# A change to a kernel

A Trainium2 kernel in Tile. Each change is traced through the code before it is run; then its result is given, and at the end why.

## The inputs

From the reference program:

~~~python
D_MODEL = 1024
BATCH = 1
SEQ = 512
DEPTH = 2
GRID_W = 64
CTX_LEN = 256
NORM_EPS = 1e-6
N_MOD = 6
POOL_WINDOWS = (2, 4, 8, 16)
POOL_GROUP = 64
POOL_WIDTH = POOL_GROUP * len(POOL_WINDOWS)
N_HEADS = 8
N_KV_HEADS = 2
HEAD_DIM = 64
Q_PER_KV = N_HEADS // N_KV_HEADS
ATTN_WIDTH = N_HEADS * HEAD_DIM
KV_WIDTH = N_KV_HEADS * HEAD_DIM
Q_BLOCK = 128
ROPE_THETA = 10000.0
HG_HEADS = 4
HG_DK = 64
HG_DV = 64
HG_WIDTH = HG_HEADS * HG_DK
HG_CHUNK = 16
D_FF = ((8 * D_MODEL + 3 * 256 - 1) // (3 * 256)) * 256
IN_SIZES = (POOL_WIDTH,
            ATTN_WIDTH, KV_WIDTH, KV_WIDTH,
            HG_WIDTH, HG_WIDTH,
            HG_WIDTH, HG_WIDTH,
            HG_WIDTH,
            D_MODEL, D_MODEL, D_MODEL)
IN_WIDTH = sum(IN_SIZES)
IN_SPLITS = tuple(int(s) for s in np.cumsum(IN_SIZES)[:-1])
kernel_name = "hybrid_pool_gqa_hgrn2_dit_trunk"
_drawn_inputs = setup_inputs
def setup_inputs(seed: int = 0) -> dict:
    key = jax.random.key(seed)
    ks = jax.random.split(key, 24)
    f32 = jnp.float32
    nrm = lambda k, shape, s: jax.random.normal(k, shape, f32) * s
    return {
        'x': nrm(ks[0], (BATCH, SEQ, D_MODEL), 1.0),
        'c': nrm(ks[1], (BATCH, D_MODEL), 1.0),
        'ctx': nrm(ks[2], (BATCH, CTX_LEN, D_MODEL), 1.0),
        'c_ctx': nrm(ks[3], (D_MODEL,), 1.0),
        'w_ada': nrm(ks[4], (DEPTH, D_MODEL, N_MOD * D_MODEL), 0.5 * D_MODEL ** -0.5),
        'b_ada': nrm(ks[5], (DEPTH, N_MOD * D_MODEL), 0.01),
        'norm1_w': 1.0 + nrm(ks[6], (DEPTH, D_MODEL), 0.02),
        'w_in': nrm(ks[7], (DEPTH, D_MODEL, IN_WIDTH), D_MODEL ** -0.5),
        'pool_w': nrm(ks[8], (DEPTH, len(POOL_WINDOWS), POOL_GROUP, POOL_GROUP), POOL_GROUP ** -0.5),
        'pool_scale': 1.0 + nrm(ks[9], (DEPTH, POOL_WIDTH), 0.1),
        'q_norm_w': 1.0 + nrm(ks[10], (DEPTH, HEAD_DIM), 0.02),
        'k_norm_w': 1.0 + nrm(ks[11], (DEPTH, HEAD_DIM), 0.02),
        'hg_lb_logits': nrm(ks[12], (DEPTH, 2, HG_WIDTH), 0.5),
        'hg_norm_w': 1.0 + nrm(ks[13], (DEPTH, HG_DV), 0.02),
        'w_branch_pool': nrm(ks[14], (DEPTH, POOL_WIDTH, D_MODEL), POOL_WIDTH ** -0.5),
        'w_branch_attn': nrm(ks[15], (DEPTH, ATTN_WIDTH, D_MODEL), ATTN_WIDTH ** -0.5),
        'w_branch_hg': nrm(ks[16], (DEPTH, HG_WIDTH, D_MODEL), HG_WIDTH ** -0.5),
        'w_out': nrm(ks[17], (DEPTH, D_MODEL, D_MODEL), D_MODEL ** -0.5),
        'norm2_w': 1.0 + nrm(ks[18], (DEPTH, D_MODEL), 0.02),
        'w_ffn_in': nrm(ks[19], (DEPTH, D_MODEL, 2 * D_FF), D_MODEL ** -0.5),
        'w_ffn_out': nrm(ks[20], (DEPTH, D_FF, D_MODEL), D_FF ** -0.5),
    }
def setup_inputs(seed=0):
    import zlib
    import numpy as np
    out = dict(_drawn_inputs(seed))
    spreads = {}
    factors = {'ctx': 5.298,
     'b_ada': 3.652,
     'norm1_w': 6.532,
     'pool_scale': 2.673,
     'q_norm_w': 8.0,
     'k_norm_w': 8.0,
     'hg_norm_w': 8.0,
     'norm2_w': 6.79}
    for name, (base, spread) in spreads.items():
        noise = np.random.default_rng([zlib.crc32(name.encode()), seed]).standard_normal(out[name].shape)
        drawn = base * np.exp(spread * noise) if base else spread * noise
        out[name] = jnp.asarray(drawn.astype(out[name].dtype))
    for name, factor in factors.items():
        out[name] = (out[name] * factor).astype(out[name].dtype)
    return out
~~~

## The kernel

This version passes the check below. Parts that the changes do not touch are left out, as marked.

~~~python
from contextlib import ExitStack
import concourse.bass as bass
import concourse.tile as tile
from concourse import mybir
from concourse._compat import with_exitstack
F32 = mybir.dt.float32
F32R = mybir.dt.float32r
I32 = mybir.dt.int32
U8 = mybir.dt.uint8
AF = mybir.ActivationFunctionType
ALU = mybir.AluOpType
AX = mybir.AxisListType
PSUM = bass.MemoryType.PSUM
P = 128
SEQ = 512
CTX = 256
TOK = SEQ + CTX
D = 1024
KD = D // P
DEPTH = 2
NH = 8
NKV = 2
HD = 64
D_FF = 2816
NF = D_FF // P
FPARTS = ((0, 8), (8, 7), (15, 7))
EPS = 1e-6
LAT = (0, SEQ)
CT = (SEQ, TOK)
N_CM = 34
# ... lines 31 to 40 stand in the diff
def K(k):
    return C.get(f"{k}@{LAYER[0]}", C[k])
POOL_WINDOWS = (2, 4, 8, 16)
def view(t, p0, n, off, dims):
    a = t[:]
    ps = a.ap[0][0]
# ... lines 47 to 52 left out
def trunk_kernel(ctx: ExitStack, tc: tile.TileContext, io):
    nc = tc.nc
    cst = ctx.enter_context(tc.tile_pool(name="cst", bufs=1))
    pg = ctx.enter_context(tc.tile_pool(name="pg", bufs=NG))
    pw = ctx.enter_context(tc.tile_pool(name="pw", bufs=1))
    pt = ctx.enter_context(tc.tile_pool(name="pt", bufs=1))
    ps = ctx.enter_context(tc.tile_pool(name="ps", bufs=1, space=PSUM))
    dr = ctx.enter_context(tc.tile_pool(name="dr", bufs=1, space=bass.MemoryType.DRAM))
    def gt(name, shape=(P, 2, TOK), dtype=F32):
        return pg.tile(list(shape), dtype, tag="G", name=name)
    def t2(name, n, dtype=F32):
        return pt.tile([P, n], dtype, tag="t2", name=name, bufs=K("t2"), padded_shape=[P, 512])
    def t3(name):
        return pt.tile([P, TOK], F32, tag="t3", name=name, bufs=K("t3"))
    def gate_tile(name, n=TOK):
        return pt.tile([P, n], F32, tag="gate", name=name, bufs=3, padded_shape=[P, TOK + 32])
    def pd(name):
        return ps.tile([P, 512], F32, tag="d", name=name, bufs=2)
    def pm(name):
        return ps.tile([P, 1024], F32, tag="m", name=name, bufs=2)
    def px(k, name):
# ... lines 74 to 82 stand in the diff
    cs = cst.tile([P, KD, 2], F32, name="cs")
# ... lines 84 to 99 stand in the diff
        mstage = pg.tile([P, 7, P], F32, tag="G", name="mstage", padded_shape=[P, 12, P])
        nc.gpsimd.dma_start(mstage, io["masks"])
        nc.vector.tensor_copy(masks, mstage)
        for name, shape in (
            ("rcos", [P, 4, HD]),
# ... lines 105 to 112 stand in the diff
        t = pt.tile([P, n], F32, tag="rs_t", name="rs_t", bufs=3)
        nc.vector.tensor_scalar(x, ss, scale, EPS, ALU.mult, ALU.add)
        nc.vector.tensor_scalar(y, x.bitcast(I32), 1, None, ALU.logical_shift_right)
        nc.vector.tensor_scalar(y, y, -1.0, float(0x5F3759DF), ALU.mult, ALU.add)
        yf = y.bitcast(F32)
        for _ in range(3):
            nc.vector.scalar_tensor_tensor(t, yf, -0.5, yf, ALU.mult, ALU.mult)
            nc.vector.tensor_tensor(t, t, x, ALU.mult)
            nc.vector.scalar_tensor_tensor(yf, t, 1.5, yf, ALU.add, ALU.mult)
        return yf
    def ada_chunk(l, c, nvec):
        rt = pt.tile([P, 32 * nvec], F32, tag="ada_r", name="ada_r", bufs=2, padded_shape=[P, 64])
        for g in range(4):
            acc = pt.tile([P, nvec * 256], F32, tag="acc", name="acc", bufs=1, padded_shape=[P, 512])
            acc = acc.rearrange("p (v c) -> p v c", v=nvec)
            for kh in range(4):
                w = pw.tile([P, 2, 256], F32, tag="wr", name="wa", bufs=NWR)
                nc.sync.dma_start(w, io["w_ada"][l, 4 * c + g][:, kh * 512 : (kh + 1) * 512])
                for k in range(2):
                    kk = 2 * kh + k
# ... lines 133 to 142 left out
            tp = t2("ada_t", nvec * 256)
# ... lines 144 to 170 left out
    def tick(us):
        if ada_jobs:
            ada_time[0] += us
            while ada_jobs and ada_time[0] >= K("ada"):
                ada_time[0] -= K("ada")
                if next(ada_jobs[0], True):
                    ada_jobs.pop(0)
    def ada_drain(n):
        while len(ada_jobs) > n:
            run(ada_jobs.pop(0))
    ada = [cst.tile([P, 2, 48], F32, tag=f"ada{l}", name=f"ada{l}") for l in range(DEPTH)]
    amul = [cst.tile([P, 2, 2, KD], F32, tag=f"amul{l}", name=f"amul{l}") for l in range(DEPTH)]
    def modmul(l, n, nvec):
        sc = 8 if n == 0 else 32
        nc.vector.scalar_tensor_tensor(
            amul[l][:, n, 0:nvec, :],
            ada[l][:, 0:nvec, sc : sc + 8],
            1.0,
            normw[:, l, n, :].unsqueeze(1).to_broadcast([P, nvec, KD]),
            ALU.add,
            ALU.mult,
# ... lines 192 to 198 stand in the diff
        nt = w // P
        acc = pt.tile([P, 256], F32, tag="nacc", name="nacc", bufs=3)
        for d in range(KD):
            if d >= KD - ntail:
                yield
            if d == 0:
                nc.scalar.activation(acc, xsl(x, d, a, b), AF.Square)
            else:
                sq = pt.tile([P, 256], F32, tag="tq", name="nsq", bufs=K("tq"))
                nc.scalar.activation(sq, xsl(x, d, a, b), AF.Square)
                nc.vector.tensor_tensor(acc, acc, sq, ALU.add)
        yield
        ss = pm("nrm_t")[:, 0:nt]
        for j in range(nt):
            nc.tensor.matmul(
                ss[:, j : j + 1], acc[:, j * P : (j + 1) * P], ones, start=True, stop=True
# ... lines 215 to 228 stand in the diff
                r[:, j : j + 1].to_broadcast([P, P]),
                ident,
                start=True,
                stop=True,
# ... lines 233 to 248 stand in the diff
            for d in range(KD):
                shift(h[d][:, 0, a:b], h[d][:, 1, a:b], ts[d], ada[l][:, v, sh + d : sh + d + 1])
    def shift(hi, lo, t, sh):
        nc.scalar.activation(hi, t, AF.Identity, bias=sh)
        nc.vector.scalar_tensor_tensor(lo, t, sh, hi.bitcast(F32), ALU.add, ALU.subtract)
    def split(hi, lo, src, eng=None):
        nc.scalar.copy(hi, src)
        (eng or nc.vector).tensor_tensor(lo, src, hi.bitcast(F32), ALU.subtract)
    nld = [0]
    def pool_lo():
        k = K("wlq" if wide[0] else "wlp")
        return k and nld[0] % k == 0
    def load_w(src, kc, ncol=P):
        pad = [P, 1024 // ncol, ncol]
        hp = pad[1] // 2
        hi = pw.tile([P, kc, ncol], F32R, tag="wh", name="wh", bufs=3, padded_shape=pad)
        lo = pw.tile([P, kc, ncol], F32R, tag="wl", name="wl", bufs=3, padded_shape=pad)
        for k in range(0, kc, hp):
            n = min(hp, kc - k)
            raw = pw.tile([P, n, ncol], F32, tag="wr", name="wr", bufs=NWR, padded_shape=[P, hp, ncol])
            nc.sync.dma_start(raw, src[:, k * ncol : (k + n) * ncol])
# ... lines 270 to 273 left out
    def dgroup(wts, acts, grp, evac, ticks=True):
        s, e = grp
        wide[1] += 1
        o = (po if wide[0] and wide[1] % 2 else pd)("dn")
        nk = len(wts)
        for i, (w, a) in enumerate(zip(wts, acts)):
            for j in range(3):
                nc.tensor.matmul(
                    o[:, : e - s],
                    w[1] if j == 2 else w[0],
                    (a[1] if j == 1 else a[0])[:, s:e],
                    start=(i == 0 and j == 0),
                    stop=(i == nk - 1 and j == 2),
                )
        evac(o[:, : e - s], s, e)
        if ticks:
            tick((e - s) * nk * 3 / 2400)
    def E(c):
        return nc.gpsimd if c == "p" else nc.vector
# ... lines 293 to 303 stand in the diff
                st[0] += c
    def chain(*gens):
        for g in gens:
            yield from g
    def dense_g(wts, acts, groups, evac):
        for g in groups:
            dgroup(wts, acts, g, evac)
# ... lines 311 to 317 stand in the diff
        def advance():
            for n in list(pend):
                if next(n, 0) == 0:
                    pend.remove(n)
        for n in norms:
            next(n)
        for g, n in zip(groups, norms):
            for wts, acts, ev in tail:
                dgroup(wts, acts, g, ev, False)
# ... lines 327 to 335 stand in the diff
                if g in jg:
                    dgroup(wts, acts, g, ev, False)
                    advance()
    def wk(hl, n):
        return [(hl[0][:, k], hl[1][:, k]) for k in range(n)]
    def ak(tiles):
        return [(t[:, 0], t[:, 1]) for t in tiles]
    lbs = cst.tile([P, 2, 4], F32, name="lbs")
    def lower_bounds():
        lbl = pt.tile([P, DEPTH, 4], F32, tag="tq", name="lb", bufs=K("tq"), padded_shape=[P, DEPTH, P])
        nc.gpsimd.dma_start(lbl, io["lb"])
        m = pt.tile([P, 4], F32, tag="lbm", name="lbm")
        e = pt.tile([P, 2, 4], F32, tag="lbe", name="lbe")
        s = pt.tile([P, 4], F32, tag="lbsum", name="lbsum")
        nc.vector.tensor_tensor(m, lbl[:, 0], lbl[:, 1], ALU.max)
        nc.vector.tensor_tensor(e, lbl, m.unsqueeze(1).to_broadcast([P, 2, 4]), ALU.subtract)
        nc.scalar.activation(e, e, AF.Exp)
        nc.vector.tensor_tensor(s, e[:, 0], e[:, 1], ALU.add)
# ... lines 354 to 384 stand in the diff
            tp[:, 0:16].rearrange("p (j v) -> p v j", v=2),
            b_ada[:, 0, sl].unsqueeze(1).to_broadcast([P, 2, 8]),
            ALU.add,
        )
        if c:
            modmul(0, 0, 2)
    def layer(l, x, carry):
        LAYER[0] = l
        last = l == DEPTH - 1
        qgroups = [LAT] if last else [CT, LAT]
        agroups = [CT, LAT]
        halves = [(0, 256), (256, SEQ)]
        thirds = [CT] + halves
        two = halves if last else thirds
        qtok = SEQ if last else TOK
        nqt = qtok // P
        h = [gt(f"h{l}_{d}", dtype=F32R) for d in range(KD)]
        ha = ak(h)
        qkn = cst.tile([P, 2, HD], F32, tag="qkn", name="qkn")
# ... lines 404 to 410 stand in the diff
            f2 = gt("f2")
            jobs = []
            for dirn in range(2):
                def ev(o, s, e, dirn=dirn):
                    lb = lbs[:, 0, 2 * dirn + j : 2 * dirn + j + 1]
                    ol = lbs[:, 1, 2 * dirn + j : 2 * dirn + j + 1]
                    f = f2[:, 1 - dirn, s:e]
                    k = k2[:, dirn, s:e]
                    nc.scalar.activation(f, o, AF.Sigmoid)
                    nc.scalar.activation(k, o, AF.Sigmoid, scale=-1.0)
# ... lines 421 to 432 stand in the diff
        def hg_proj_g(j, res):
            yield from chain(*(dense_g(*jb) for jb in hg_proj(j, res)))
        chunk_sets = [(0, 4)] if last else [(0, 4), (4, 2)]
        def hg_mix(j, qd, q2, k2, f2):
            at = gt("at", [P, 2, 6, P])
            for lev in range(8):
                m = 1 << (lev - 1) if lev else 0
                if lev:
                    km = t3("km")
                    nc.scalar.copy(
                        km[:, :qtok].rearrange("p (b q i) -> p b q i", q=2, i=m),
                        view(k2, 0, P, 0, [[2 * m, qtok // (2 * m)], [TOK + m, 2], [1, m]]),
                    )
                for c0, cn in chunk_sets:
                    o = pm("lv")
                    for c in range(c0, c0 + cn):
# ... lines 449 to 461 left out
                    src = o.rearrange("p (h c t) -> p h c t", h=2, c=4)[:, :, :cn]
                    dst = at[:, :, c0 : c0 + cn]
                    if lev:
                        mk = masks[:, lev - 1].unsqueeze(1).unsqueeze(1).to_broadcast([P, 2, cn, P])
                        nc.vector.copy_predicated(dst, mk, src)
                    else:
                        nc.scalar.copy(dst, src)
                    yield 0.5
# ... lines 470 to 472 left out
                nq2 = qtok // (2 * m)
                oq = view(q2, 0, P, 0, [[2 * m, nq2], [TOK + m, 2], [1, m]])
                iq = view(f2, 0, P, m, [[2 * m, nq2], [TOK - m, 2], [0, m]])
                E(K("oq")).tensor_tensor(oq, oq, iq, ALU.mult)
                for a, pa in ((0, 1), (1, 0)):
                    ok = view(k2, 0, P, a * (TOK + m), [[2 * m, nb2], [1, m]])
                    ik = view(f2, 0, P, pa * TOK + pa * m, [[2 * m, nb2], [0, m]])
                    E(K(f"ok{a}")).tensor_tensor(ok, ok, ik, ALU.mult)
                pv = view(f2, 0, P, 0, [[TOK, 2], [2 * m, nb2]])
                pv1 = view(f2, 0, P, m, [[TOK, 2], [2 * m, nb2]])
                E(K("f2")).tensor_tensor(pv, pv, pv1, ALU.mult)
# ... lines 484 to 492 stand in the diff
                    for c in range(c0, c0 + cn):
                        oo = (a * 4 + c - c0) * P
                        nc.tensor.transpose(o[:, oo : oo + P], k2[:, a, c * P : (c + 1) * P], ident)
# ... lines 496 to 501 stand in the diff
                        oo = (a * 4 + c - c0) * P
                        nc.tensor.matmul(
                            u[:, oo : oo + P],
                            kt[:, a, c],
                            hv[:, c, j * P : (j + 1) * P],
# ... lines 507 to 509 left out
                        us[a, c] = (u, oo)
                yield 1.5
                for a, order in ((0, (4, 5, 0, 1, 2, 3)), (1, (5, 4, 3, 2, 1, 0))):
                    for i in range(5):
                        c, cnext = order[i], order[i + 1]
                        if not c0 <= c < c0 + cn:
                            continue
                        u_, oo = us[a, c]
                        for hh in range(2):
                            r = slice(64 * hh, 64 * hh + 64)
                            src = u_[r, oo + 64 * hh : oo + 64 * hh + 64]
                            dst = st[r, a, cnext, r]
# ... lines 522 to 528 left out
            for c0, cn in chunk_sets:
                w = cn * P
                o = po("hgo")
                for c in range(c0, c0 + cn):
                    oo = slice((c - c0) * P, (c - c0 + 1) * P)
                    first = True
                    for a in range(2):
                        if (a, c) in ((0, 4), (1, 5)):
                            continue
                        nc.tensor.matmul(
                            o[:, oo],
                            st[:, a, c],
                            q2[:, 1 - a, c * P : (c + 1) * P],
                            start=first,
                            stop=False,
                        )
                        first = False
                    for hh in range(2):
                        nc.tensor.matmul(
                            o[64 * hh : 64 * hh + 64, oo],
                            hv[:, c, j * P + 64 * hh : j * P + 64 * hh + 64],
                            at[:, hh, c],
                            start=False,
# ... lines 552 to 589 stand in the diff
                sg = t2("sg", 512)
                nc.scalar.activation(sg[:, : e - s], o, AF.Silu)
                dst = hg32[0][:, j, s:e]
                nc.vector.tensor_tensor(dst, dst, sg[:, : e - s], ALU.mult)
            yield from dense_g(wk(cm(6 + j), KD), ha, qgroups, ev)
        def tm_weights(i):
            out = []
            for kp in range(2):
                hl = load_w(io["w_tm"][l, i, kp], 4, 256)
                out += [(hl[0][:, k], hl[1][:, k]) for k in range(4)]
            return out
        def tm(wts, t):
            o = pd("tm")
            for k in range(KD):
                for jj in range(3):
                    lhs = h[k][:, 1 if jj == 1 else 0, t * P : (t + 1) * P]
                    nc.tensor.matmul(
                        o[:, :256],
                        lhs,
                        wts[k][1 if jj == 2 else 0],
# ... lines 610 to 613 left out
        def qk_norm(o, nh, t, which):
            w = nh * HD
            n = f"qk{which}"
            sq = pt.tile([P, w], F32, tag="tq", name="qsq", bufs=K("tq"), padded_shape=[P, 256])
            nc.scalar.activation(sq, o, AF.Square)
            ss = pt.tile([P, nh], F32, tag=n + "ss", name="qss", bufs=2)
# ... lines 620 to 642 left out
        def tm_hv():
            wts = tm_weights(0)
            for t in (4, 5, 0, 1, 2, 3):
                o = tm(wts, t)
                nc.scalar.copy(hv[:, t], o[:, 0:256])
                yield 4.4
        def tm_kv():
            wts = tm_weights(1)
            for t in (4, 5, 0, 1, 2, 3):
                o = tm(wts, t)
                vv = o[:, 128:256].rearrange("p (g k) -> p g k", g=NKV)
                nc.scalar.copy(vhl[:, t, :, 0:HD], vv)
                nc.vector.tensor_tensor(
                    vhl[:, t, :, HD:P], vv, vhl[:, t, :, 0:HD].bitcast(F32), ALU.subtract
                )
                kv = qk_norm(o[:, 0:128], NKV, t, 1)
                kh = pt.tile([P, NKV, 2, 2, HD], F32R, tag="kh", name="kh", bufs=K("kh"))
                bc = kv.unsqueeze(2).to_broadcast([P, NKV, 2, HD])
                nc.scalar.copy(kh[:, :, 0], bc)
                nc.vector.tensor_tensor(kh[:, :, 1], bc, kh[:, :, 0].bitcast(F32), ALU.subtract)
                tp = px(K("trt"), "ktr")
                for g in range(NKV):
                    for a in range(2):
                        oo = (2 * g + a) * P
                        nc.tensor.transpose(
                            tp[:, oo : oo + P],
                            kh[:, g, a].rearrange("p d k -> p (d k)").bitcast(F32),
                            ident,
                        )
                for g in range(NKV):
                    nc.scalar.copy(
                        kab[g][:, :, t * P : (t + 1) * P],
                        tp[:, g * 256 : g * 256 + 256].rearrange("p (a t) -> p a t", a=2),
                    )
                yield 4.9
        def tm_q(hq):
            qt.extend([gt(f"qt{2 * hq + i}", [P, 2, TOK], F32R) for i in range(2)])
            wts = tm_weights(2 + hq)
            for t in range(nqt):
                o = tm(wts, t)
                q = qk_norm(o[:, :256], NH // 2, t, 0)
                qh = pt.tile([P, NH // 2, 2, HD], F32R, tag="kh", name="qh", bufs=K("kh"))
                split(qh[:, :, 0], qh[:, :, 1], q)
                tp = px(K("trt"), "qtr")
                for hd in range(NH // 2):
                    nc.tensor.transpose(
                        tp[:, hd * P : (hd + 1) * P],
                        qh[:, hd].rearrange("p d k -> p (d k)").bitcast(F32),
                        ident,
                    )
                for i in range(2):
                    nc.scalar.copy(
                        qt[2 * hq + i][:, :, t * P : (t + 1) * P],
                        tp[:, i * 256 : (i + 1) * 256].rearrange("p (a t) -> p a t", a=2),
                    )
                yield 4.9
# ... lines 699 to 708 left out
        def attn_pair(i):
# ... lines 710 to 712 left out
            for hh in range(2):
# ... lines 714 to 717 left out
                for t0, nt, k0, nk in units:
                    nkeys = nk * P
                    pts = [gt("ptp", [P, 2, 3, 256], F32R) for _ in range((nk + 2) // 3)]
                    for t in range(t0, t0 + nt):
# ... lines 722 to 743 left out
                        se = K("scale")[ntile[0] % len(K("scale"))]
# ... lines 745 to 749 left out
                        for b, k1 in enumerate(range(0, nk, 3)):
                            kn = min(3, nk - k1)
                            nptr[0] += 1
                            tp = px(K("ptt")[nptr[0] % len(K("ptt"))], "ptr")
# ... lines 754 to 777 left out
                    dst = a32[r, t0 * P : t0 * P + w]
# ... lines 779 to 781 left out
        def pool_tile(n_):
            return pg.tile([P, TOK + 32], F32, tag="G", name=n_, padded_shape=[P, 2 * TOK])
        segs = [(LAT, 0)] if last else [(LAT, 0), (CT, SEQ + 16)]
        pus = []
        def pool_proj(j):
            u = gate_tile("pu", TOK + 32)
            for (s, e), off in segs:
                nc.gpsimd.memset(u[:, off : off + 8], 0.0)
                nc.gpsimd.memset(u[:, off + 8 + e - s : off + 16 + e - s], 0.0)
            offs = dict((s, off) for (s, _), off in segs)
            pus.append(u)
            yield from dense_g(
                wk(cm(8 + j), KD), ha, qgroups,
                lambda o, s, e: nc.scalar.copy(u[:, offs[s] + 8 : offs[s] + 8 + e - s], o),
            )
        def pool_branch():
# ... lines 798 to 800 left out
            for j in range(2):
# ... lines 802 to 807 left out
                def sh(dst, src, a, b, rows, margin):
                    E(K("pb")).tensor_tensor(
                        dst[rows, margin : n - margin],
                        src[rows, margin + a : n - margin + a],
                        src[rows, margin + b : n - margin + b],
                        ALU.add,
                    )
                sh(sa, u, -1, 0, lo, 1)
                if j == 0:
                    E(K("pb")).tensor_copy(sb[0:64, 8 : n - 8], sa[0:64, 8 : n - 8])
# ... lines 818 to 821 left out
                    E(K("pb")).tensor_copy(sb[0:64, 8 : n - 8], sa[0:64, 8 : n - 8])
                    sh(sb, sa, -4, 4, hi, 8)
                for (s, e), off in segs:
                    ii = slice(off + 8, off + 8 + e - s)
                    E(K("pb")).tensor_scalar(
                        sb[:, off + 16 : off + e - s],
                        sb[:, off + 16 : off + e - s],
                        prc[:, j, 0:1],
                        None,
                        ALU.mult,
                    )
                    for p_, c_ in ((off + 8, 1), (off + e - s, 9)):
                        E(K("pb")).tensor_tensor(
                            sb[:, p_ : p_ + 8], sb[:, p_ : p_ + 8], prc[:, j, c_ : c_ + 8], ALU.mult
                        )
                    E(K("pb")).tensor_tensor(sb[:, ii], sb[:, ii], u[:, ii], ALU.subtract)
# ... lines 838 to 841 left out
                    nc.scalar.activation(
                        sa[:, ii], o[:, : e - s], AF.Copy, scale=pscale[:, l, j : j + 1]
                    )
                    split(out[:, 0, s:e], out[:, 1, s:e], sa[:, ii], E(K("sp")))
                outs.append(out)
            return outs
        def gate(d, b, raw, out, tag="gate"):
            if tag == "t3":
                sg = t3("gate")
            else:
                sg = gate_tile("gate")
            out.append(sg)
            f = AF.Identity if raw else AF.Sigmoid
            yield from dense_g(
                wk(cm(10 + 3 * d + b), KD), ha, qgroups,
                lambda o, s, e: nc.scalar.activation(sg[:, s:e], o, f),
# ... lines 858 to 880 stand in the diff
                nc.gpsimd.dma_start(xs[:, 2 * i : 2 * i + 2, :], x[i][:, :, :SEQ])
# ... lines 882 to 898 stand in the diff
            split(hgo[j][:, 0, :qtok], hgo[j][:, 1, :qtok], hg32[0][:, j, :qtok], E(K("sp")))
        attn_split((2, 3))
        pouts = pool_branch()
        bacts = [ak(pouts), ak(ao), ak(hgo)]
        y = []
        y32 = []
        def y_split(d, s, e):
            if d == len(y):
                y.append(gt(f"y{d}", dtype=F32R))
            split(y[d][:, 0, s:e], y[d][:, 1, s:e], y32[d // 2][:, d % 2, s:e])
        for d in range(KD):
            gates = early
            if d == 1 and not last:
                ada_jobs.extend(
# ... lines 913 to 915 left out
            if d:
                gates = []
                for b in range(3):
                    run(gate(d, b, False, gates))
            wb = wk(load_w(io["w_br"][l, d], KD), KD)
            br = []
            for b, (k0, kn) in ((2, (6, 2)), (1, (2, 4)), (0, (0, 2))):
# ... lines 923 to 925 left out
                def ev(o, s, e, sg=sg):
# ... lines 927 to 938 left out
                E(K("ysum")[0]).tensor_tensor(yd, gates[0][:, s:e], gates[1][:, s:e], ALU.add)
                E(K("ysum")[1]).tensor_tensor(yd, yd, gates[2][:, s:e], ALU.add)
# ... lines 941 to 951 left out
        def resid(x, d, gcol):
            def ev(o, s, e):
# ... lines 954 to 966 left out
        first = [(ld(), acts, ev) for ld, acts, ev in wo[:3]]
# ... lines 968 to 974 left out
        h2 = [gt(f"h2{l}_{d}", dtype=F32R) for d in range(KD)]
        h2a = ak(h2)
        def ffn_jobs(f0, fn, g):
            jobs = []
# ... lines 979 to 992 left out
        for f0, fn in FPARTS:
            g = []
            if f0 == 0:
                jobs = []
# ... lines 997 to 1000 left out
                jobs = jobs[3:]
            else:
                jobs = ffn_jobs(f0, fn, g)
# ... lines 1004 to 1006 left out
            def ldo(d):
                src = io["w_f2"][l, f0 * KD * P * P + d * fn * P * P :][: fn * P * P]
                return wk(load_w(src.rearrange("(p c) -> p c", p=P), fn), fn)
            def evo(d):
                r = resid(x, d, 40)
                def ev(o, s, e):
# ... lines 1013 to 1017 left out
            if f0 + fn == NF and not last:
                carry = out_jobs[5:]
# ... lines 1020 to 1027 left out
    x, carry = xt, []
    for l in range(DEPTH):
        x, carry = layer(l, x, carry)
def _consts():
# ... lines 1032 to 1052 left out
    c["rsin"] = np.ascontiguousarray(sin.reshape(4, P, HD).transpose(1, 0, 2))
    rc = np.zeros((P, 2, 17), f)
    for gi, w in enumerate(POOL_WINDOWS):
# ... lines 1056 to 1058 left out
        rc[64 * (gi % 2) : 64 * (gi % 2) + 64, gi // 2] = np.concatenate([[f(1) / f(w)], r[:8], r[-8:]])[None]
    c["prc"] = rc
    return c
def _layout(inp):
    import numpy as np
    def ct(w, kt):
        l, k, n = w.shape
        return w.reshape(l, kt, P, n // P, P).transpose(0, 3, 2, 1, 4).reshape(l, n // P, P, kt * P)
    a = {}
    xx = np.concatenate([inp["x"][0], inp["ctx"][0]], 0)
    a["xT"] = xx.T.reshape(KD, P, TOK).transpose(1, 0, 2)
    a["cvec"] = np.stack([inp["c"][0], inp["c_ctx"]], -1).reshape(KD, P, 2).transpose(1, 0, 2)
    a["b_ada"] = inp["b_ada"].reshape(DEPTH, 48, P).transpose(2, 0, 1)
    a["normw"] = np.stack([inp["norm1_w"], inp["norm2_w"]], 1).reshape(DEPTH, 2, KD, P).transpose(3, 0, 1, 2)
# ... lines 1073 to 1078 stand in the diff
    for j in range(2):
        order += [zf + j, zb + j, hq + j]
    order += [hg, hg + 1, po, po + 1]
    for d in range(KD):
        order += [gp + d, gp + 8 + d, gp + 16 + d]
    a["w_cm"] = wi[:, order]
    w = inp["w_in"]
    tm = np.stack([w[:, :, c : c + 256] for c in (1280, 768, 256, 512)], 1)
    a["w_tm"] = tm.reshape(DEPTH, 4, 2, 4, P, 256).transpose(0, 1, 2, 4, 3, 5).reshape(DEPTH, 4, 2, P, 1024)
    a["w_br"] = ct(np.concatenate([inp["w_branch_pool"], inp["w_branch_attn"], inp["w_branch_hg"]], 1), KD)
    a["w_o"] = ct(inp["w_out"], KD)
    f1 = ct(inp["w_ffn_in"], KD)
    a["w_f1"] = f1[:, [i + NF * b for i in range(NF) for b in range(2)]]
    w2 = inp["w_ffn_out"]
    a["w_f2"] = np.concatenate(
        [ct(w2[:, f0 * P : (f0 + fn) * P], fn).reshape(DEPTH, -1) for f0, fn in FPARTS], 1
    )
    pw = np.zeros((DEPTH, 2, P, P), np.float32)
    for gi in range(4):
        r = slice(64 * (gi % 2), 64 * (gi % 2) + 64)
# ... lines 1099 to 1106 left out
def kernel(**inputs):
# ... lines 1108 to 1112 left out
    io = {
        k: nc.dram_tensor(k + "_dram", v.shape, mybir.dt.from_np(v.dtype), kind="ExternalInput").ap()
        for k, v in arrays.items()
    }
    io["out"] = nc.dram_tensor("out_dram", (P, KD, SEQ), F32, kind="ExternalOutput").ap()
# ... lines 1118 to 1122 left out
~~~

## The check

Each version is built for the chip and then run in the instruction-level simulator with its race detector on. The run must end, and the outputs must be finite and agree with the reference within bounds. A version can fail by a data race, a semaphore race, a deadlock, NaN or inf, wrong values, a read of memory that it has not written, or a refusal by the build. The simulator fills memory that was never written with NaN and refuses most reads of bytes that still belong to an earlier tile. Tile gives a tile its slot at its first write; tiles of one tag take their slots in the order in which the code first writes them, while other ready work may be reordered; a deadlock over slots is found when the kernel is built. The race detector takes semaphore waits and drains, with what follows from them, as order. Queue order serves between TensorE's matmuls and transposes, except in the row-tile case below; on another engine it does not order a compute instruction's write after an earlier compute instruction's read, whatever the distance. It also counts as data races, when nothing orders them, two engines on one PSUM bank and 32-partition quadrant, reads included; two matmuls from different row tiles of one tiling mode into one bank and quadrant; and two Pool instructions in which different Q7 cores both read or both write the same 16 partitions, the cores being counted from each operand's start partition. A wait on an engine's compute instruction covers its earlier compute instructions. Most reads of SBUF or PSUM bytes last written under another tensor's name are refused, padding included.

## Change 1, to the kernel above

~~~diff
--- before.py
+++ after.py
@@ -31,10 +31,11 @@
 NG = 21
 NWR = 4
 C = dict(
+    tail=0, hgc="v",
     scale="vap", wlp=2, rope="vvvvv", oq="p", ok0="p", ok1="v", f2="v",
     w1=92.0, w2=40.0, w3=34.0, w4=18.0, m1=15.0, m2=15.0, a3=70.0, a4=70.0,
     order1="vk1", order2="q0", order3="q1", t3=4, tq=3, t2=2, nm=6, kh=2,
-    trt="t", ptt="t", pvt="t", pb="v", sp="v", ysum="vv", ada=4.4, hgt="t", lvb=2, wlq=0, kmv="a", eg=3, ndn=0,
+    trt="t", ptt="t", pvt="t", pb="v", sp="v", ysum="vv", ada=4.4, hgt="t", lvb=2, wlq=0, kmv="a", eg=3, o1="vkj", ORD=("q0", "Q1", "pP", "ttt"), f1=1.0, f2s=1.0, f3=1.0, f4=1.0, h1=0, h2=0, h3=0, h4=0,
 )
 C.update({"ysum": "pv", "w3@1": 28, "w2@1": 50, "pb@0": "p", "w4@1": 24, "ok1@1": "p"})
 LAYER = [0]
@@ -74,9 +75,9 @@
         return {"t": po, "d": pd, "m": pm}[k](name)
     def po(name):
         return ps.tile([P, 512], F32, tag="t", name=name, bufs=2)
-    def const(name, shape, dtype=F32):
+    def const(name, shape, dtype=F32, eng=None):
         t = cst.tile(list(shape), dtype, tag=name, name=name)
-        nc.gpsimd.dma_start(t, io[name])
+        (eng or nc.gpsimd).dma_start(t, io[name])
         return t
     cvec = cst.tile([P, KD, 2], F32, tag="cvec", name="cvec")
     nc.sync.dma_start(cvec, io["cvec"])
@@ -84,16 +85,20 @@
     nc.scalar.activation(cs, cvec, AF.Silu)
     ones = cst.tile([P, 1], F32, name="ones")
     nc.vector.memset(ones, 1.0)
+    halfsel = cst.tile([P, 2], F32, name="halfsel")
+    nc.vector.memset(halfsel, 0.0)
+    nc.vector.memset(halfsel[0:64, 0:1], 1.0)
+    nc.vector.memset(halfsel[64:P, 1:2], 1.0)
     xt = []
     for i in range(KD // 2):
-        t = gt(f"x0_{i}")
-        nc.sync.dma_start(t, io["xT"][:, 2 * i : 2 * i + 2, :])
-        xt.append(t)
+        xt.append(gt(f"x0_{i}"))
+    def load_x(s, e):
+        for i, t in enumerate(xt):
+            nc.sync.dma_start(t[:, :, s:e], io["xT"][:, 2 * i : 2 * i + 2, s:e])
+    load_x(*CT)
     ident = const("ident", [P, P])
     b_ada = const("b_ada", [P, DEPTH, 48])
     normw = const("normw", [P, DEPTH, 2, KD])
-    hgn = const("hgn", [P, DEPTH])
-    pscale = const("pscale", [P, DEPTH, 2])
     masks = cst.tile([P, 7, P], U8, name="masks_u8")
     late = {}
     def load_late():
@@ -105,8 +110,10 @@
             ("rsin", [P, 4, HD]),
             ("prc", [P, 2, 17]),
             ("sel", [P, P]),
+            ("hgn", [P, DEPTH]),
+            ("pscale", [P, DEPTH, 2]),
         ):
-            late[name] = const(name, shape)
+            late[name] = const(name, shape, eng=nc.sync)
     def rsqrt(ss, n, scale):
         x = pt.tile([P, n], F32, tag="rs_x", name="rs_x", bufs=3)
         y = pt.tile([P, n], I32, tag="rs_y", name="rs_y", bufs=3)
@@ -192,7 +199,6 @@
         )
     def xsl(x, d, a, b):
         return x[d // 2][:, d % 2, a:b]
-    rbs = []
     def norm(l, n, x, h, grp, ntail):
         a, b = grp
         w = b - a
@@ -215,14 +221,7 @@
             )
         r = rsqrt(ss, nt, 1.0 / D)
         yield
-        first = ntail == 0
-        if not first:
-            rb = pm("nrm_b")[:, 0:256]
-        else:
-            if not rbs:
-                big = pm("nrm_b")
-                rbs.extend(big[:, i : i + 256] for i in (512, 256, 0))
-            rb = rbs.pop()
+        rb = pm("nrm_b")[:, 0:256]
         for j in range(nt):
             nc.tensor.matmul(
                 rb[:, j * P : (j + 1) * P],
@@ -233,16 +232,18 @@
             )
         v = 1 if a >= SEQ else 0
         sh = 0 if n == 0 else 24
+        first = l == 0 and n == 0 and v
         ts = []
+        if first:
+            yield
         for d in range(KD):
             xd = xsl(x, d, a, b)
             t = xd if first else pt.tile([P, w], F32, tag="tq", name="nt", bufs=K("tq"), padded_shape=[P, 256])
+            ts.append(t)
             nc.vector.scalar_tensor_tensor(
                 t, xd, amul[l][:, n, v, d : d + 1], rb[:, :w], ALU.mult, ALU.mult
             )
-            if first:
-                ts.append(t)
-            else:
+            if not first:
                 shift(h[d][:, 0, a:b], h[d][:, 1, a:b], t, ada[l][:, v, sh + d : sh + d + 1])
         if first:
             yield
@@ -293,11 +294,15 @@
     def run(gen):
         for _ in gen:
             pass
-    def weave(*streams):
-        live = [[0.0, total, gen] for gen, total in streams]
+    def weave(*streams, hp=0):
+        live = [[0.0, total, gen, i == 0] for i, (gen, total) in enumerate(streams)]
         while live:
             st = min(live, key=lambda s: s[0] / s[1])
-            c = next(st[2], None)
+            if st[3] and hp:
+                with tc.high_priority(hp):
+                    c = next(st[2], None)
+            else:
+                c = next(st[2], None)
             if c is None:
                 live.remove(st)
             else:
@@ -311,7 +316,7 @@
             yield (g[1] - g[0]) * len(wts) * 3 / 2400
     def dense(wts, acts, groups, evac):
         run(dense_g(wts, acts, groups, evac))
-    def boundary(tail, head, norm_of, groups, hooks=()):
+    def boundary(tail, head, norm_of, groups):
         tail = [(ld(), acts, ev) for ld, acts, ev in tail]
         norms = [norm_of(g, len(tail)) for g in groups]
         pend = []
@@ -327,9 +332,6 @@
                 next(n)
                 advance()
             pend.append(n)
-        for hook in hooks:
-            hook()
-            advance()
         head = head()
         for g in groups:
             for wts, acts, jg, ev in head:
@@ -354,31 +356,31 @@
         nc.vector.reciprocal(s, s)
         nc.vector.tensor_tensor(lbs[:, 0], e[:, 1], s, ALU.mult)
         nc.vector.tensor_tensor(lbs[:, 1], e[:, 0], s, ALU.mult)
-    def ada_first(c, part, acc):
-        acc.append(pd("ada_p"))
-        for g in (2 * part, 2 * part + 1):
-            for kh in range(2):
-                w = pg.tile([P, 4, 256], F32, tag="G", name="wa0", padded_shape=[P, 6, 256])
-                nc.sync.dma_start(w, io["w_ada"][0, 4 * c + g][:, kh * 1024 : (kh + 1) * 1024])
-                for k in range(4):
-                    kk = 4 * kh + k
-                    nc.tensor.matmul(
-                        acc[part][0:2, (g % 2) * 256 : (g % 2 + 1) * 256],
-                        cs[:, kk, :],
-                        w[:, k],
-                        start=(kk == 0),
-                        stop=(kk == KD - 1),
-                    )
-        if part == 0:
-            return
+    def ada_first(c):
+        acc = pd("ada_p")
+        for k in range(KD):
+            w = pg.tile([P, 4, 256], F32, tag="G", name="wa0", padded_shape=[P, 6, 256])
+            nc.sync.dma_start(w, io["w_ada0"][c, k])
+            for g in range(4):
+                nc.tensor.matmul(
+                    acc[32 * g : 32 * g + 2, 0:256],
+                    cs[:, k, :],
+                    w[:, g],
+                    start=(k == 0),
+                    stop=(k == KD - 1),
+                    tile_position=(0, 32 * g),
+                )
         tp = po("ada_t")
-        for hf in range(2):
-            row = t2("ada_r", 512)
-            nc.scalar.copy(row[0:2], acc[hf][0:2])
-            for j in range(4):
-                nc.tensor.transpose(
-                    tp[:, (4 * hf + j) * 2 : (4 * hf + j) * 2 + 2], row[0:2, j * P : (j + 1) * P], ident[0:2, 0:2]
-                )
+        rows = [t2("ada_r", D // 2), t2("ada_r", D // 2)]
+        for g in range(4):
+            r = rows[g % 2][0:2, g // 2 * 256 : g // 2 * 256 + 256]
+            if g % 2:
+                nc.vector.tensor_copy(r, acc[32 * g : 32 * g + 2, 0:256])
+            else:
+                nc.scalar.copy(r, acc[32 * g : 32 * g + 2, 0:256])
+            for j in range(2):
+                i = 2 * (2 * g + j)
+                nc.tensor.transpose(tp[:, i : i + 2], r[:, j * P : (j + 1) * P], ident[0:2, 0:2])
         sl = slice(8 * c, 8 * c + 8)
         nc.vector.tensor_tensor(
             ada[0][:, :, sl],
@@ -404,7 +406,7 @@
         nc.gpsimd.dma_start(qkn, io["qkn"][:, l])
         def cm(i):
             return load_w(io["w_cm"][l, i], KD)
-        def hg_proj(j, res):
+        def hg_proj(j, res, before=None):
             qd = gt("qd")
             q2 = gt("q2")
             k2 = gt("k2")
@@ -421,12 +423,16 @@
                     if l:
                         nc.vector.tensor_scalar(f, f, ol, lb, ALU.mult, ALU.add)
                         nc.vector.tensor_scalar(k, k, ol, None, ALU.mult)
+                if before:
+                    before[dirn]()
                 jobs.append((wk(cm(3 * j + dirn), KD), ha, agroups, ev))
             def evq(o, s, e):
                 nc.scalar.copy(qd[:, 0, s:e], o)
                 nc.vector.tensor_tensor(q2[:, 0, s:e], f2[:, 0, s:e], qd[:, 0, s:e], ALU.mult)
                 nc.vector.tensor_tensor(q2[:, 1, s:e], f2[:, 1, s:e], qd[:, 0, s:e], ALU.mult)
                 nc.vector.tensor_tensor(qd[:, 1, s:e], k2[:, 0, s:e], k2[:, 1, s:e], ALU.add)
+            if before:
+                before[2]()
             jobs.append((wk(cm(3 * j + 2), KD), ha, qgroups, evq))
             res += [qd, q2, k2, f2]
             return jobs
@@ -484,9 +490,6 @@
             pc = pt.tile([P, 2, 6], F32, tag="pc", name="pc", bufs=2)
             nc.vector.tensor_copy(pc, view(f2, 0, P, 0, [[TOK, 2], [P, 6]]))
             kt = gt("kt", [P, 2, 6, P])
-            st = gt("st", [P, 2, 6, P])
-            nc.gpsimd.memset(st, 0.0)
-            us = {}
             for c0, cn in ((4, 2), (0, 4)):
                 o = pm("ktp")
                 for a in range(2):
@@ -496,6 +499,11 @@
                 nc.scalar.copy(
                     kt[:, :, c0 : c0 + cn], o.rearrange("p (a c t) -> p a c t", a=2, c=4)[:, :, :cn]
                 )
+            yield 0.7
+            st = gt("st", [P, 2, 6, P])
+            nc.gpsimd.memset(st, 0.0)
+            us = {}
+            for c0, cn in ((4, 2), (0, 4)):
                 u = pm("u")
                 for a in range(2):
                     for c in range(c0, c0 + cn):
@@ -552,38 +560,39 @@
                             stop=True,
                         )
                 yield 1.0
-                o32 = t2("o32", 512)
-                nc.scalar.copy(o32[:, :w], o[:, :w])
-                tp = px(K("hgt"), "hgt")
-                for c in range(cn):
-                    nc.tensor.transpose(
-                        tp[:, c * P : (c + 1) * P], o32[:, c * P : (c + 1) * P], ident
-                    )
-                yield 0.5
-                sq = t2("hsq", 512)
-                nc.scalar.activation(sq[:, :w], tp[:, :w], AF.Square)
-                ss = pt.tile([P, 8], F32, tag="hss", name="hss", bufs=2)
-                nc.vector.tensor_reduce(
-                    ss[:, : 2 * cn], sq[:, :w].rearrange("p (c k) -> p c k", k=HD), AX.X, ALU.add
-                )
-                r = rsqrt(ss[:, : 2 * cn], 2 * cn, 1.0 / HD)
-                on = t2("on", 512)
-                nc.vector.tensor_tensor(
-                    on[:, :w].rearrange("p (c k) -> p c k", k=HD),
-                    tp[:, :w].rearrange("p (c k) -> p c k", k=HD),
-                    r.unsqueeze(2).to_broadcast([P, 2 * cn, HD]),
-                    ALU.mult,
-                )
-                tb = px(K("hgt"), "hgb")
-                for c in range(cn):
-                    nc.tensor.transpose(tb[:, c * P : (c + 1) * P], on[:, c * P : (c + 1) * P], ident)
                 if not hg32:
                     hg32.append(gt("hg32"))
-                s = c0 * P
-                nc.scalar.activation(
-                    hg32[0][:, j, s : s + w], tb[:, :w], AF.Copy, scale=hgn[:, l : l + 1]
+                dst = hg32[0][:, j, c0 * P : c0 * P + w]
+                nc.scalar.copy(dst, o[:, :w])
+                if K("tail"):
+                    tails.append(hg_norm(dst, cn))
+                else:
+                    yield from hg_norm(dst, cn)
+        tails = []
+        def hg_norm(o, cn):
+            w = cn * P
+            sq = t2("hsq", 512)
+            nc.scalar.activation(sq[:, :w], o, AF.Square)
+            yield 0.5
+            ss = px(K("hgt"), "hss")[:, : 2 * cn]
+            for c in range(cn):
+                nc.tensor.matmul(
+                    ss[:, 2 * c : 2 * c + 2], sq[:, c * P : (c + 1) * P], halfsel, start=True, stop=True
                 )
-                yield 0.5
+            r = rsqrt(ss, 2 * cn, 1.0 / HD)
+            rw = t2("hrw", 512)
+            src = r.unsqueeze(2).to_broadcast([P, 2 * cn, HD])
+            rv = rw[:, :w].rearrange("p (c k) -> p c k", k=HD)
+            if K("hgc") == "a":
+                nc.scalar.copy(rv, src)
+            else:
+                E(K("hgc")).tensor_copy(rv, src)
+            yield 0.5
+            rb = px(K("hgt"), "hgb")
+            for c in range(cn):
+                nc.tensor.transpose(rb[:, c * P : (c + 1) * P], rw[:, c * P : (c + 1) * P], ident)
+            nc.vector.scalar_tensor_tensor(o, o, hgn[:, l : l + 1], rb[:, :w], ALU.mult, ALU.mult)
+            yield 0.5
         hg32 = []
         def hg_gate(j):
             def ev(o, s, e):
@@ -858,23 +867,38 @@
             )
         pr = [[], []]
         early = []
-        hooks = []
-        if l == 0:
-            sc, sh = [], []
-            def hook_sh():
-                ada_first(0, 0, sh)
-                ada_first(0, 1, sh)
-            hooks = [lambda: ada_first(1, 0, sc), lambda: ada_first(1, 1, sc), hook_sh]
-        def head_proj():
+        def head_proj(before=None):
             return [
                 (w, acts, thirds if groups == agroups else halves, ev)
-                for w, acts, groups, ev in hg_proj(0, pr[0])
+                for w, acts, groups, ev in hg_proj(0, pr[0], before)
             ]
+        def start():
+            n = [norm(l, 0, x, h, g, 0) for g in thirds]
+            next(n[0])
+            next(n[0])
+            next(n[0])
+            ada_first(1)
+            next(n[0])
+            ada_first(0)
+            jobs = head_proj((lambda: next(n[0], 0), lambda: 0, lambda: load_x(*halves[0])))
+            load_x(*halves[1])
+            steps = {
+                (0, 0): (0, 0), (0, 1): (1,), (0, 2): (1,),
+                (1, 0): (1,),  (1, 1): (2,), (1, 2): (2, 2),
+            }
+            for gi, g in enumerate(thirds):
+                for ji, (wts, acts, jg, ev) in enumerate(jobs):
+                    dgroup(wts, acts, g, ev, False)
+                    for i in steps.get((gi, ji), ()):
+                        next(n[i], 0)
         wide[0] = False
-        boundary(carry, head_proj, lambda g, k: norm(l, 0, x, h, g, k), thirds, hooks)
+        if l == 0:
+            start()
+        else:
+            boundary(carry, head_proj, lambda g, k: norm(l, 0, x, h, g, k), thirds)
         if l == 0:
             load_late()
-        rcos, rsin, prc = (late[k] for k in ("rcos", "rsin", "prc"))
+        rcos, rsin, prc, hgn, pscale = (late[k] for k in ("rcos", "rsin", "prc", "hgn", "pscale"))
         if l:
             xs = dr.tile([P, KD, SEQ], F32, name="xs")
             for i in range(KD // 2):
@@ -882,17 +906,28 @@
         hv = gt("hv", [P, 6, 256])
         vhl = gt("vhl", [P, 6, NKV, P], F32R)
         kab = [gt(f"kab{i}", [P, 2, TOK], F32R) for i in range(NKV)]
-        one = {
-            "v": tm_hv, "k": tm_kv, "1": lambda: hg_proj_g(1, pr[1]), "q": lambda: tm_q(0), "0": lambda: hg_gate(0),
+        items = {
+            "v": (lambda: tm_hv(), 26),
+            "k": (lambda: tm_kv(), 28),
+            "j": (lambda: hg_proj_g(1, pr[1]), 23.4 if not last else 20.8),
+            "q": (lambda: tm_q(0), 4.9 * nqt),
+            "Q": (lambda: tm_q(1), 4.9 * nqt),
+            "0": (lambda: hg_gate(0), 0.01 * qtok),
+            "1": (lambda: hg_gate(1), 0.01 * qtok),
+            "p": (lambda: pool_proj(0), 0.01 * qtok),
+            "P": (lambda: pool_proj(1), 0.01 * qtok),
+            "g": (lambda: gate(0, len(early), True, early, "gate"), 0.01 * qtok),
+            "t": (lambda: gate(0, len(early), True, early, "t3"), 0.01 * qtok),
         }
-        weave((hg_mix(0, *pr[0]), K("m1")), (chain(*(one[c]() for c in K("order1"))), K("w1")))
-        weave((hg_mix(1, *pr[1]), K("m2")), (chain(*(one[c]() for c in K("order2"))), K("w2")))
-        one.update({"q": lambda: tm_q(1), "1": lambda: hg_gate(1)})
-        weave((chain(attn_pair(0), attn_pair(1)), K("a3")), (chain(*(one[c]() for c in K("order3"))), K("w3")))
+        def fill(order, scale):
+            return chain(*(items[c][0]() for c in order)), sum(items[c][1] for c in order) * scale
+        weave((hg_mix(0, *pr[0]), 15), fill(K("o1"), K("f1")), hp=K("h1"))
+        weave((hg_mix(1, *pr[1]), 15), fill(K("ORD")[0], K("f2s")), hp=K("h2"))
+        weave((chain(attn_pair(0), attn_pair(1)), 70), fill(K("ORD")[1], K("f3")), hp=K("h3"))
         attn_split((0, 1))
-        weave((chain(attn_pair(2), attn_pair(3)), K("a4")), (chain(*(pool_proj(j) for j in range(2))), K("w4")))
-        for b in range(3):
-            run(gate(0, b, True, early, "t3" if b < K("eg") else "gate"))
+        weave((chain(attn_pair(2), attn_pair(3)), 70), fill(K("ORD")[2], K("f4")), hp=K("h4"))
+        for c in K("ORD")[3]:
+            run(items[c][0]())
         wide[0] = True
         hgo = [gt(f"hgo{j}", dtype=F32R) for j in range(2)]
         for j in range(2):
@@ -1073,6 +1108,9 @@
     a["w_ada"] = (
         inp["w_ada"].reshape(DEPTH, KD, P, 24, 256).transpose(0, 3, 2, 1, 4).reshape(DEPTH, 24, P, KD * 256)
     )
+    a["w_ada0"] = (
+        inp["w_ada"][0, :, : 2 * D].reshape(KD, P, 2, D).transpose(2, 0, 1, 3).reshape(2, KD, P, D)
+    )
     wi = ct(inp["w_in"], KD)
     po, hq, zf, zb, hg, gp = 0, 8, 12, 14, 16, 18
     order = []
~~~

### Trace

1. Hunks in order.
- `C`: new knobs (`tail=0`, `hgc="v"`, `o1`, `ORD`, `f*`, `h*=0`).
- `const` gains `eng`.
- New cst tile `halfsel` [128,2]. `xt` is now loaded by column range through `load_x`, CT first. `hgn` and `pscale` move to `load_late`, on the sync queue.
- `norm`: `rbs` goes, `rb` always comes from `pm`. `first` now means layer 0, n 0, context group, with one more yield.
- `weave` gains `hp`. `boundary` loses `hooks`.
- `ada_first(c)`: eight `wa0` tiles (tag G), one `pd` bank, four column tiles, rows in tag t2, `tp` from `po`.
- `hg_proj` gains `before`.
- `hg_mix`: `st` and `us` move after the `kt` loop, which splits in two. The head norm is rewritten as `hg_norm`.
- `start()` replaces `boundary` for layer 0 and drives the norm generators by a `steps` table.
- The `items` table and fill orders. `_layout` adds `w_ada0`.

2. `halfsel`: `memset(halfsel, 0.0)`, then `halfsel[0:64, 0:1]` and `halfsel[64:P, 1:2]` set to 1. Every byte is written before use. 8 bytes per partition is negligible.

3. `load_x(*CT)` writes columns 512..767 of the four `xt` tiles. The later loads write 0..255 and 256..511. The column ranges are disjoint and each precedes its reader: `before[2]` and `load_x(*halves[1])` are both issued before any `next(n[1], 0)` or `next(n[2], 0)`. This closes.

4. `w_ada0`: the shape is `reshape(KD, P, 2, D).transpose(2, 0, 1, 3)` = [2, 8, 128, 1024], so `io["w_ada0"][c, k]` is [128, 1024] for chunk c and contraction tile k. It fills `w` [128, 4, 256], and `w[:, g]` holds columns 256g..256g+255. The values match.

5. `ada_first` matmuls: for k = 0, each g writes `acc[32 * g : 32 * g + 2, 0:256]` with start. Do the four starts clear one another's bits in the one bank? The Trainium skill's PSUM page gives the zero region as bank × quadrants written, and each g has its own quadrant. They are column tiles of one row tile (rows 0..127), which that page allows in one bank at once. The output start partition 32g equals the column position. Closed.

6. `ada_first` evacuation: g = 0, 2 go to `rows[0]` by ScalarE, g = 1, 3 to `rows[1]` by VectorE, at column `g // 2 * 256`. Two t2 slots suffice for the two rows. The transpose index `i = 2 * (2 * g + j)` runs 0, 2, ..., 14, giving the eight chunks in order, as read by `tp[:, 0:16].rearrange("p (j v) -> p v j", v=2)`. Could ScalarE and VectorE meet in the bank? They read different quadrants, and Tile serialises two engines in a bank. Closed.

7. `norm` yields are counted with `ntail` = 0. `if d >= KD - ntail` asks d >= 8 and never yields. Yields are: (a) after the squares, (b) after `rsqrt`. If `first`: (c) before the scaling, (d) before the shifts. Hence a context norm needs five `next` calls to write `h`, and a latent norm needs three: squares; `ss` and `rsqrt`; then `rb`, scaling and `shift` into `h`.

8. Context, `n[0]`: `start` calls `next(n[0])` three times, reaching (c). `ada_first(1)` then writes `amul` through `modmul(0, 0, 2)`. The fourth call scales, reaching (d). `ada_first(0)` writes the shifts. `before[0]` makes the fifth call, and `shift` writes `h[d][:, 0, 512:768]` and `[:, 1, ...]`. The generator is then exhausted. Thus group 0's products read written columns. The two calls of `(0, 0): (0, 0)` return the default 0 and do nothing.

9. Latent first half, `n[1]`, group (0, 256) at gi = 1. The loop body is `dgroup(wts, acts, g, ev, False)` and only afterwards `for i in steps.get((gi, ji), ())`. Calls on `n[1]`: after (0, 1), the first, squares; after (0, 2), the second, `ss` and `rsqrt`; after (1, 0), the third. Is the third call ahead of the first use of columns 0..255? No. At (1, 0) `dgroup` with g = (0, 256) is emitted first, taking `(a[1] if j == 1 else a[0])[:, s:e]`, that is `h[0][:, 0, 0:256]` for its first matmul. The only writer of those bytes under `h` is `shift(h[d][:, 0, a:b], ...)` in the third call, later in program order. Tile derives dependencies from that order, so the read comes first and the write waits behind it as write-after-read.

10. Could anything else have written these columns under `h`? `before[0]` advances only `n[0]`, `before[1]` is `lambda: 0`, `before[2]` only loads x. `start` makes its unconditional calls on `n[0]` alone. `n[1]` has no earlier call.

11. What stands in those bytes? Tag G has 21 slots: four `xt`, sixteen `wa0` over two calls, then the eight `h`. Four plus sixteen leaves at most one fresh slot, so most `h` tiles take slots that `wa0` held. A `wa0` fills elements 0..1023 of a slot, and `h[d][:, 0, 0:256]` covers elements 0..255. Those bytes still belong to the earlier tile, and in a fresh slot they were never written. Either way the read is illegitimate.

12. Second half, `n[2]`: (1, 1) one call, (1, 2) two calls, so three before gi = 2. That group is served in time, so the shortfall is only in `n[1]`.

13. Slot cycle at the start: `wa0` tiles are released by matmuls that need only `cs` and their own DMA, and `acc` has two `pd` banks. The `h` tiles wait for these alone. No cycle appears.

14. `hg_norm`: `sq` as stationary with `halfsel` moving gives [token, 2] sums per head, `rsqrt` with 1/64, then the broadcast copy and transposes bring the factor back to feature-major. The last multiply has one PSUM input (`rb`), `o` and `hgn` in SBUF, all starting at partition 0. `hgn` is bound from `late` before `hg_mix` runs. Closed. `st` is zeroed by `memset` before the `us` loop uses it. With `hp` = 0 `weave` is as before.

15. Weighing: step 9 is fixed by program order, independent of schedule, and is met in the first head projection of layer 0. Nothing earlier fails. The forecast is a refused read of `h` bytes that no write under that tile has covered.

Verdict before the run: it reads memory that it has not written, or goes out of bounds (chance of passing: 4 in 100).

### Result

The version read memory that it had not written, or went out of bounds.

~~~text
RuntimeError: Attempt to read data for sbuf tensor h0_0_102 (id: 23) accessed memory that's uninitialized
~~~

## Trying a fix

Step 9 found this: `h0_0_102` is `h[0]` of layer 0, read by the group (0, 256) products at (1, 0) ahead of the third `next` on `n[1]`. A repair must emit that call before gi = 1; moving it to (0, 2) mirrors `n[2]`.

~~~diff
--- before.py
+++ after.py
@@ -884,6 +884,6 @@
             load_x(*halves[1])
             steps = {
-                (0, 0): (0, 0), (0, 1): (1,), (0, 2): (1,),
-                (1, 0): (1,),  (1, 1): (2,), (1, 2): (2, 2),
+                (0, 0): (0, 0), (0, 1): (1,), (0, 2): (1, 1),
+                (1, 1): (2,), (1, 2): (2, 2),
             }
             for gi, g in enumerate(thirds):
~~~

With one call at (0, 1) and two at (0, 2), `n[1]` writes columns 0..255 of all eight `h` tiles before any product of gi = 1. Its x columns, `amul` and `ada` are written earlier. `ss` and `rb` fit the two `pm` buffers, and each `nt` tile is used up by its `shift` at once, so no new slot cycle is visible. What remains is a second fault behind the early stop, perhaps in the rewritten `hg_norm`, which seems unlikely. Chance of passing: 86 in 100.

The patched version passed the check.

The passing run confirms the cause and finds no second fault; the patched version was not run on a chip. The patch cures the fault and keeps the change. No product is emitted between `rsqrt` and `rb` of `n[1]` any more; the one at (1, 0) now comes after both. "A repair must emit that call before gi = 1" is too narrow: ahead of the `dgroup` at (1, 0) is enough. The idle `(0, 0): (0, 0)` calls remain.

## Why change 1 failed

The deciding rule is Tile's: a reader emitted before its only writer does not wait for that writer, because dependencies follow program order. Before the change, `boundary` ran three hooks with an `advance()` after each, all ahead of `head()` and its products; `start` left that order to the table.

A chip would be harmed (not run): the emitted order makes the product use whatever bytes the slot holds, so the first projection's columns 0 to 255 are wrong.

The trace in hindsight. The forecast was right. Step 9 decided it, resting on step 7's count of three calls. Step 10 correctly excludes another writer, and step 12's count for `n[2]` holds. In step 11, "most `h` tiles take slots that `wa0` held" rests on slot choice, and the finding does not need it. The first run stopped at this read and said nothing about the new head norm in step 14; the patched version passed with that norm in place.

To carry over. When a change drives generators by a hand-written step table, count the `next` calls each needs until its writing segment, and check that the last of them is emitted before the first reader of those columns.
